# A change to a kernel

A Trainium2 kernel in raw Bass. Each change is traced through the code before it is run; then its result is given, and at the end why.

## The inputs

From the reference program:

~~~python
D_MODEL = 1024
BATCH = 1
SEQ = 512
DEPTH = 1
GRID_W = 64
Q_BLOCK = 128
ROPE_THETA = 10000.0
EPS = 1e-6
H_A = 8
QK_NOPE = 64
QK_ROPE = 32
V_DIM_A = 64
Q_LORA = 256
KV_LORA = 128
H_B = 8
KV_B = 2
HD_B = 64
D_FF = 4 * D_MODEL
PLE_DIM = 256
IN_SPLITS = [Q_LORA, KV_LORA + QK_ROPE, H_B * HD_B, KV_B * HD_B, KV_B * HD_B, D_MODEL, D_MODEL]
D_IN = sum(IN_SPLITS)
DEPTH_2 = 2
N_A_LAYERS = DEPTH_2 // 2
N_B_LAYERS = DEPTH_2 - N_A_LAYERS
GDN_HEADS = 8
GDN_DK = 128
GDN_DV = 128
GDN_QK_WIDTH = GDN_HEADS * GDN_DK
GDN_V_WIDTH = GDN_HEADS * GDN_DV
GDN_CONV = 4
GDN_CHUNK = 64
GDN_IN_WIDTH = 2 * GDN_QK_WIDTH + 2 * GDN_V_WIDTH + 2 * GDN_HEADS
FOX_HEADS = 16
FOX_HD = 64
FOX_WIDTH = FOX_HEADS * FOX_HD
FOX_QBLOCK = 128
KV_WIDTH = 2 * FOX_WIDTH + FOX_HEADS
D_FF_2 = int(math.ceil(8 * D_MODEL / 3 / 256) * 256)
RMS_EPS = 1e-6
_drawn_inputs = setup_inputs
def setup_inputs(seed=0):
    out = dict(first_inputs(seed))
    for name, value in second_inputs(seed + 1).items():
        if name != "x":
            out[name + "_2"] = value
    return out
def setup_inputs(seed=0):
    import zlib
    import numpy as np
    out = dict(_drawn_inputs(seed))
    spreads = {}
    factors = {'g_mix': 4.895, 'g_qa': 8.0, 'g_kva': 5.612, 'g_qn': 8.0, 'g_kn': 8.0, 'g_ple': 25.83}
    for name, (base, spread) in spreads.items():
        noise = np.random.default_rng([zlib.crc32(name.encode()), seed]).standard_normal(out[name].shape)
        drawn = base * np.exp(spread * noise) if base else spread * noise
        out[name] = __import__('jax').numpy.asarray(drawn.astype(out[name].dtype))
    for name, factor in factors.items():
        out[name] = (out[name] * factor).astype(out[name].dtype)
    return out
~~~

## The kernel

This version passes the check below. Parts that the changes do not touch are left out, as marked.

~~~python
import math
import numpy as np
P = 128
T = 512
TT = T // P
D = 1024
DT = D // P
EPS = 1e-6
GRID_W = 64
ROPE_THETA = 10000.0
HEADS = 8
NOPE, ROPE, DV_A = 64, 32, 64
# ... lines 13 to 27 left out
SOLVE = 32
# ... lines 29 to 82 left out
    def __init__(self, first, i=0, per_turn=0):
# ... lines 84 to 87 left out
        self.first, self.i, self.per_turn = first, i, per_turn
class Stage:
# ... lines 90 to 93 left out
    def sem(self, name):
        s = self.stack.enter_context(self.nc.semaphore(f"{self.label}_{name}"))
        self.sems.append(s)
        return s
# ... lines 98 to 117 left out
class Weights:
    def __init__(self, nc, enter, plan, packed):
# ... lines 120 to 124 left out
        self.high = enter(nc.sbuf_tensor("weights_high", [P, 2, CHUNK], f32r))
        self.low = enter(nc.sbuf_tensor("weights_low", [P, 2, CHUNK], f32r))
        self.loaded = [enter(nc.semaphore(f"weights_loaded_{s}")) for s in range(2)]
        self.high_ready = enter(nc.semaphore("weights_high_ready"))
# ... lines 129 to 138 left out
        for _, segments in plan:
# ... lines 140 to 170 left out
        if chunk.first in self.apart:
# ... lines 172 to 202 left out
        first = self.start[name] + 1
# ... lines 204 to 219 left out
def weight_plan(w):
# ... lines 221 to 226 left out
    def halves(matrix, n, at, half):
# ... lines 228 to 250 left out
    def gdn_tiles():
        first = [GH * P + 256 * i for i in range(4)] + [256 * i for i in range(4)] + [2 * GH * P + 256 * i for i in range(4)]
        features = [cols(gdn, DT, 256, fixed(at)) for at in first]
        decay = cols(gdn, DT, 2 * GH, fixed(GDN_QKV + D), 1)
        gates = [halves(gdn, T, fixed(GDN_QKV + T * side), half) for side in range(2) for half in range(2)]
        return features[:1] + [decay] + features[1:] + gates
    def fox_tiles():
# ... lines 258 to 260 left out
        values = [halves(kv, 512, fixed(D + 512 * side), half) for side in range(2) for half in range(2)]
# ... lines 262 to 280 left out
def pack_weights(plan):
    chunks, shapes = [], []
    for name, segments in plan:
        shapes.append((name, [(turns, [(kt, cols, count) for kt, cols, _, count in items]) for turns, items in segments]))
        for turns, items in segments:
            for i in range(turns):
                for kt, cols, part, _ in items:
# ... lines 288 to 302 left out
def build_program(nc, w, plan, constants, tables, out):
# ... lines 304 to 320 left out
    with ctx:
        weights = Weights(nc, enter, plan, w["weights"])
        const = enter(nc.sbuf_tensor("const", [P, N_SMALL_CONST], f32))
        gains = enter(nc.sbuf_tensor("gains", [P, N_GAINS], f32))
        conv = enter(nc.sbuf_tensor("conv", [P, N_CONV], f32))
        x = enter(nc.sbuf_tensor("x_stream", [P, DT, T], f32))
        square_sum = enter(nc.sbuf_tensor("square_sum", [P, T], f32))
        psum = enter(nc.psum_tensor("psum", [P, 8, T], f32))
        def constant(name):
            at, n = CONST_AT[name]
            return const[:, at:at + n]
        identity, ones = constant("identity"), constant("ones")
        def gain(name, tile=0):
            at = GAIN_AT[name] + tile
            return gains[:, at:at + 1]
        def product(bank, w_parts, a_parts, first, last):
            (wh, wl), (ah, al) = w_parts, a_parts
# ... lines 338 to 348 stand in the diff
            for bank, sl in columns:
                last = nc.tensor.matmul(psum[:, bank, :], wh[:, k, sl], xl, start=False, stop=k == DT - 1)
                if k == DT - 1:
                    last.then_inc(weights.products, 1)
        def block_one(gates, split):
            q_a, k_a = place("q_a", 64, [P, HEADS, T]), place("k_a", 80, [P, HEADS, T])
            v_a, qk_b, v_b = place("v_a", 96, [P, TT, HEADS * DV_A]), place("qk_b", 104, [P, 6, T]), place("v_b", 116, [P, TT, KV_B * HD_B])
            pairs = [LatentPair(n, q_a, k_a, v_a) for n in range(HEADS // 2)] + [GroupedPair(n, qk_b, v_b) for n in range(HEADS // 2)]
            front(gates, split, q_a, k_a, v_a, qk_b, v_b, pairs)
        def front(gates, split, q_a, k_a, v_a, qk_b, v_b, pairs):
# ... lines 359 to 362 left out
            factor, latent_ring = place("factor_1", 146, [P, T]), place("latent_ring", 148, [P, 2, T])
# ... lines 364 to 370 left out
            lower, upper = slice(0, HD_B), slice(HD_B, P)
# ... lines 372 to 378 left out
            with stage("front", 152) as s:
                entry = NextEntry(s, "mixer", lambda t: gain("g_mix", t), split, factor, 6, 7, squares)
                latent_stat, head_stat = s.sbuf("latent_stat", [P, 3, 2 * TT], f32), s.sbuf("head_stat", [P, 3, 6 * TT * 2], f32)
                const_in, gains_in, conv_in, table_in = [s.sem(n) for n in ("const_in", "gains_in", "conv_in", "table_in")]
                x_in = [s.sem(f"x_in_{n}") for n in range(4)]
                freed, k_read, tanh_ready = s.sem("freed"), s.sem("k_read"), s.sem("tanh_ready")
                values_turned, values_read = s.sem("values_turned"), s.sem("values_read")
                (latent_squared, latent_added, latent_summed, latent_mean, latent_root, latent_inverted, latent_spread,
                 latent_scaled, latent_high, latent_low) = [s.sem("latent_" + n) for n in (
                    "squared", "added", "summed", "mean", "root", "inverted", "spread", "scaled", "high", "low")]
                head_squared, head_summed, head_mean, head_root, head_inverted, head_spread, normed = [s.sem("head_" + n) for n in (
                    "squared", "summed", "mean", "root", "inverted", "spread", "normed")]
                swapped, scaled, turned_scaled, in_place, heads_filled = [s.sem(n) for n in (
                    "swapped", "scaled", "turned_scaled", "in_place", "heads_filled")]
# ... lines 393 to 402 left out
                with nc.Block() as block:
                    @block.sync
                    def _(sp):
# ... lines 406 to 417 left out
                    def _(pe):
# ... lines 419 to 424 left out
                        def latent_sums():
                            for tile, source, ready in ((0, squares[:, 0, :], 1), (1, turned[:, 0, :], None)):
                                if ready is not None:
                                    pe.wait_ge(latent_added, ready)
# ... lines 429 to 434 left out
                        def latent_spreads():
                            pe.wait_ge(latent_inverted, 1)
                            for tile in range(2):
                                for j in range(TT):
                                    at = TT * tile + j
                                    last = nc.tensor.transpose(psum[:, 4 + tile, j * P:(j + 1) * P],
                                                            latent_stat[:, 2, at:at + 1].broadcast_to([P, P]), identity)
# ... lines 442 to 449 left out
                        def spread_heads(n):
# ... lines 451 to 455 left out
                            for j in range(TT):
                                at = (n * TT + j) * 2
                                for half in range(2):
                                    last = nc.tensor.matmul(psum[half * HD_B:(half + 1) * HD_B, 6 + n % 2, j * P:(j + 1) * P],
                                                            head_stat[:, 2, at + half:at + half + 1].broadcast_to([P, HD_B]),
                                                            identity, start=True, stop=True)
# ... lines 462 to 530 left out
                    def _(act):
# ... lines 532 to 551 left out
                        for n in range(3):
                            target = q_split[:, 0, n, :] if n < 2 else kv_split[:, 0, :]
# ... lines 554 to 587 left out
                    def _(pool):
# ... lines 589 to 592 left out
                        for h in range(HEADS):
                            tile, buffer, _, _ = jobs[1 + h // 4]
# ... lines 595 to 601 left out
                    def _(dve):
# ... lines 603 to 607 left out
                        def rope_tile(n):
                            tile, buffer, at, scale = jobs[n]
# ... lines 610 to 715 left out
        class Attention:
# ... lines 717 to 863 left out
            def exponent(self, act, step):
# ... lines 865 to 867 left out
                for u in (2 * step, 2 * step + 1):
# ... lines 869 to 872 left out
                    nc.scalar.activation(self.prob_tiles[:, u % 6, 0:n], source, ACT.Exp, bias=self.small[:, 0, u:u + 1],
                                         scale=-1.0 if self.forget else 1.0,
                                         accum_out=self.small[:, 1, u:u + 1]).then_inc(self.exp_ready, 1)
            def store_high(self, act, step):
                pair = self.steps[step][0]
                if step % TT == TT - 1:
                    act.wait_ge(self.attended, step + 1)
                    nc.scalar.copy(self.out_split[:, 0, pair.out, :], psum[:, self.result_bank(step), :]).then_inc(self.high_ready, 1)
            def copies(self, act, step):
                n = self.keys(step)
                for u in (2 * step, 2 * step + 1):
# ... lines 884 to 886 left out
                    nc.scalar.copy(self.prob_t[:, u % 6, 0:n], psum[:, 4 + u % 2, 0:n]).then_inc(self.turned_act, 1)
# ... lines 888 to 937 left out
        def whole_tile(chunk, m, bank, split):
            high, low = weights.parts(Chunk(chunk), DT)
            sl = slice(m * P, (m + 1) * P)
            for k in range(DT):
                last = product(psum[:, bank, :], (high[:, k, sl], low[:, k, sl]),
                               (split[:, 0, k, :], split[:, 1, k, :]), k == 0, k == DT - 1)
            last.then_inc(weights.products, 1)
        class NextEntry:
            def __init__(self, s, prefix, gain_at, split, factor, sum_bank, spread_bank, squares=None, root=True):
                self.gain_at, self.split, self.factor, self.squares, self.root_taken = gain_at, split, factor, squares, root
                self.sum_bank, self.spread_bank = sum_bank, spread_bank
                self.stat = s.sbuf(prefix + "_entry_stat", [P, 4, TT], f32)
# ... lines 950 to 959 stand in the diff
                                               in1=self.split[:, 0, k, :].bitcast(f32), op0=ALU.mult,
                                               op1=ALU.subtract).then_inc(self.low_done, 1)
            def square(self, act, k):
                ring = self.squares.shape[1]
                if k > ring:
                    act.wait_ge(self.accumulated, k - ring)
                target = square_sum[:] if k == 0 else self.squares[:, k % ring, :]
                nc.scalar.activation(target, x[:, k, :], ACT.Square).then_inc(self.squared, 1)
            def accumulate(self, dve, k):
                if k == 0:
                    return
                dve.wait_ge(self.squared, k + 1)
# ... lines 972 to 975 left out
            def first_chunks(self, pe, start, banks):
                lag = 1 if start + 1 in weights.apart else 4
                for i in range(DT + lag):
                    for c, k in ((0, i), (1, i - lag)):
                        if not 0 <= k < DT or 2 * c >= len(banks):
                            continue
                        if k == 0:
                            pe.wait_ge(weights.low_ready, start + c + 1)
# ... lines 984 to 990 stand in the diff
                            last = product(psum[:, banks[2 * c + m], :], (high[:, k, sl], low[:, k, sl]),
                                           (self.split[:, 0, k, :], self.split[:, 1, k, :]), k == 0, k == DT - 1)
                            if k == DT - 1:
                                last.then_inc(weights.products, 1)
            def sum_squares(self, pe, accumulated=None):
                pe.wait_ge(self.accumulated if accumulated is None else accumulated, DT - 1)
# ... lines 997 to 1000 left out
            def spread_factor(self, pe):
                pe.wait_ge(self.inverted, 1)
                for j in range(TT):
                    last = nc.tensor.transpose(psum[:, self.spread_bank, j * P:(j + 1) * P],
                                            self.stat[:, 2, j:j + 1].broadcast_to([P, P]), identity)
                last.then_inc(self.spread, 1)
# ... lines 1007 to 1009 left out
            def copy_factor(self, act):
                act.wait_ge(self.spread, 1)
                nc.scalar.copy(self.factor[:], psum[:, self.spread_bank, :]).then_inc(self.factor_ready, 1)
# ... lines 1013 to 1022 left out
        class Merge:
            def __init__(self, s, attended, gates, merged, part):
                self.attended, self.gates, self.merged, self.part, self.start = attended, gates, merged, part, weights.start["merge"]
                self.product_read, self.summed, self.high_ready, self.low_done = [
                    s.sem(f"merge_{n}") for n in ("product_read", "summed", "high_ready", "low_done")]
            def sync(self, sp):
                weights.load_for(sp, "merge")
            def tensor(self, pe):
                for i in range(2):
                    for c in range(2):
# ... lines 1033 to 1035 left out
                        for m in range(4):
                            if i == 1:
                                pe.wait_ge(self.product_read, 4 * c + m + 1)
                            sl = slice(m * P, (m + 1) * P)
                            for k in range(4):
                                a = 4 * c + k
                                last = product(psum[:, 4 * c + m, :], (high[:, k, sl], low[:, k, sl]),
                                               (self.attended[:, 0, a, :], self.attended[:, 1, a, :]), k == 0, k == 3)
                            last.then_inc(weights.products, 1)
            def scalar(self, act):
                weights.split_high(act, Chunk(self.start + 1))
                for i in range(2):
                    weights.split_high(act, Chunk(self.start + 2 * i + 2))
                    for m in range(4):
                        act.wait_ge(self.summed, 4 * i + m + 1)
                        nc.scalar.activation(self.merged[:, 0, 4 * i + m, :], self.part[:, 0, m, :], ACT.Copy,
                                             scale=0.5).then_inc(self.high_ready, 1)
                    weights.split_high(act, Chunk(self.start + 2 * i + 3))
            def vector(self, dve):
                def gate(i, c, m):
                    chunk = self.start + 2 * i + c
                    dve.wait_ge(weights.products, weights.tiles_before[chunk] + m + 1)
                    if i == 1:
                        dve.wait_ge(self.low_done if c == 0 else self.summed, m + 1)
                    nc.vector.scalar_tensor_tensor(out=self.part[:, c, m, :], in0=self.gates[:, DT * c + 4 * i + m, :], scalar=1.0,
                                                   in1=psum[:, 4 * c + m, :], op0=ALU.add, op1=ALU.mult).then_inc(self.product_read, 1)
                def low(i, m):
                    dve.wait_ge(self.high_ready, 4 * i + m + 1)
                    nc.vector.scalar_tensor_tensor(out=self.merged[:, 1, 4 * i + m, :], in0=self.part[:, 0, m, :], scalar=0.5,
                                                   in1=self.merged[:, 0, 4 * i + m, :].bitcast(f32),
                                                   op0=ALU.mult, op1=ALU.subtract).then_inc(self.low_done, 1)
# ... lines 1067 to 1080 left out
        class MixerOut:
            def __init__(self, s, merge, entry):
                self.merge, self.entry, self.start = merge, entry, weights.start["mixer_out"]
                self.added = s.sem("mixer_added")
            def sync(self, sp):
                weights.load_for(sp, "mixer_out")
            def tensor(self, pe):
# ... lines 1088 to 1094 left out
                for t in range(2, DT):
                    if t % 2 == 0:
                        pe.wait_ge(weights.low_ready, start + t // 2 + 1)
                    if t >= 4:
                        pe.wait_ge(self.added, t - 3)
                    whole_tile(start + t // 2, t % 2, t % 4, merged)
            def scalar(self, act):
                for t in range(DT):
                    act.wait_ge(self.added, t + 1)
# ... lines 1104 to 1120 left out
        class Mlp:
            half_tiles, half_chunks = 16, 8
            out_bank = (6, 7, 4, 5, 0, 1, 2, 3)
# ... lines 1124 to 1140 left out
            def tensor(self, pe):
# ... lines 1142 to 1152 left out
                def down(half, c):
# ... lines 1154 to 1156 left out
                    for m in range(DT):
# ... lines 1158 to 1164 left out
                        sl = slice(m * P, (m + 1) * P)
# ... lines 1166 to 1211 left out
            def vector(self, dve):
                def scale(half, m):
# ... lines 1214 to 1266 left out
            def high(self, act):
                act.wait_ge(self.p_in, 16)
                for t in range(2):
                    nc.scalar.copy(self.p_split[:, 0, t, :], self.p_tiles[:, t, :]).then_inc(self.high_ready, 1)
# ... lines 1271 to 1288 left out
        class PleGate:
# ... lines 1290 to 1338 left out
            def vector(self, dve):
# ... lines 1340 to 1343 left out
                for t in range(DT + 2):
# ... lines 1345 to 1352 left out
                    if 1 <= t <= DT:
# ... lines 1354 to 1360 left out
                        nc.vector.tensor_tensor(out=x[:, t - 1, :], in0=x[:, t - 1, :], in1=self.gated[:, (t - 1) % 2, :],
                                                op=ALU.add).then_inc(self.added, 1)
# ... lines 1363 to 1367 left out
        class FinalEntry:
            sum_bank, factor_bank, residual_bank = 6, 7, 6
            def __init__(self, s, first_split, split, scratch, residual_factor):
# ... lines 1371 to 1375 left out
                (self.gains_ready, self.first_high_done, self.first_low_done, self.squared, self.gain_squared, self.accumulated,
                 self.gain_accumulated, self.summed, self.steps, self.rooted, self.inverted, self.spread, self.factor_ready,
                 self.residual_spread, self.residual_ready, self.scaled, self.high_done, self.low_done) = [s.sem(f"final_{n}") for n in (
# ... lines 1379 to 1385 left out
            def first_high(self, act, t):
                if t == 0:
                    act.wait_ge(self.gains_ready, 1)
                nc.scalar.activation(self.first_split[:, 0, t, :], x[:, t, :], ACT.Copy,
                                     scale=self.gains[:, t:t + 1]).then_inc(self.first_high_done, 1)
# ... lines 1391 to 1397 left out
            def square(self, act, t):
# ... lines 1399 to 1401 left out
                nc.scalar.activation(square_sum[:] if t == 0 else self.squares[:, t % 2, :], x[:, t, :], ACT.Square).then_inc(self.squared, 1)
                nc.scalar.activation(self.gain_sum if t == 0 else self.gain_squares[:, t % 2, :], x[:, t, :], ACT.Square,
                                     scale=gain("g_final", t)).then_inc(self.gain_squared, 1)
            def accumulate(self, dve, t):
                if t == 0:
                    return
                dve.wait_ge(self.squared, t + 1)
# ... lines 1409 to 1444 left out
            def spread_factors(self, pe):
                pe.wait_ge(self.inverted, 1)
                for j in range(TT):
                    last = nc.tensor.transpose(psum[:, self.factor_bank, j * P:(j + 1) * P],
                                            self.stat[:, 7, j:j + 1].broadcast_to([P, P]), identity)
                last.then_inc(self.spread, 1)
            def spread_residual(self, pe):
                for j in range(TT):
                    last = nc.tensor.transpose(psum[:, self.residual_bank, j * P:(j + 1) * P],
                                            self.stat[:, 6, j:j + 1].broadcast_to([P, P]), identity)
                last.then_inc(self.residual_spread, 1)
            def copy_factor(self, act):
                act.wait_ge(self.spread, 1)
                nc.scalar.copy(self.factor, psum[:, self.factor_bank, :]).then_inc(self.factor_ready, 1)
            def copy_residual_factor(self, act):
                act.wait_ge(self.residual_spread, 1)
                nc.scalar.copy(self.residual_factor, psum[:, self.residual_bank, :]).then_inc(self.residual_ready, 1)
            def high(self, act, t):
                act.wait_ge(self.scaled, t + 1)
                nc.scalar.copy(self.split[:, 0, t, :], self.ring[:, t % 4, :]).then_inc(self.high_done, 1)
            def operand(self, dve):
                dve.wait_ge(self.factor_ready, 1)
                for t in range(DT + 1):
                    if t < DT:
                        nc.vector.scalar_tensor_tensor(out=self.ring[:, t % 4, :], in0=x[:, t, :], scalar=self.gains[:, t:t + 1],
                                                       in1=self.factor, op0=ALU.mult, op1=ALU.mult).then_inc(self.scaled, 1)
                    if t >= 1:
                        dve.wait_ge(self.high_done, t)
                        nc.vector.tensor_tensor(out=self.split[:, 1, t - 1, :], in0=self.ring[:, (t - 1) % 4, :],
                                                in1=self.split[:, 0, t - 1, :].bitcast(f32), op=ALU.subtract).then_inc(self.low_done, 1)
            def residual(self, dve, t):
                if t == 0:
                    dve.wait_ge(self.residual_ready, 1)
# ... lines 1478 to 1483 stand in the diff
                self.entry, self.next_chunk, self.next_squares = following, next_chunk, next_squares
                self.squares, self.saved_tiles, self.scaled = ring[:, 0:2, :], ring[:, 2:4, :], ring[:, 4:8, :]
                self.factor = factor
                self.stat = s.sbuf(prefix + "_closing_stat", [P, 4, TT], f32)
                (self.squared, self.accumulated, self.saved, self.summed, self.mean, self.root, self.inverted) = [
                    s.sem(f"{prefix}_{n}") for n in (
                        "squared", "accumulated", "saved", "result_summed", "result_mean", "result_root", "result_inverted")]
                (self.spread, self.factor_copied, self.scaled_ready) = [
# ... lines 1492 to 1497 stand in the diff
                for j in range(TT):
# ... lines 1499 to 1506 stand in the diff
                pe.wait_ge(self.inverted, 1)
                bank = self.out_bank[1]
# ... lines 1509 to 1515 stand in the diff
                act.wait_ge(weights.products, self.last_tiles + m + 1)
# ... lines 1517 to 1534 stand in the diff
                dve.wait_ge(self.squared, m + 1)
                if m >= 2:
                    dve.wait_ge(self.accumulated, m - 1)
                nc.vector.tensor_tensor(out=square_sum[:], in0=square_sum[:], in1=self.squares[:, m % 2, :],
                                        op=ALU.add).then_inc(self.accumulated, 1)
            def factors(self, dve):
                stat = self.stat
                dve.wait_ge(self.part_summed, 1)
                part = psum[:, self.out_bank[0], 0:TT]
                if self.floor is None:
                    nc.vector.tensor_scalar(stat[:, 0, :], part, 1.0 / D, EPS, ALU.mult, ALU.add).then_inc(self.part_mean, 1)
                else:
                    nc.vector.scalar_tensor_tensor(out=stat[:, 0, :], in0=part, scalar=1.0 / D, in1=self.floor,
                                                   op0=ALU.mult, op1=ALU.add).then_inc(self.part_mean, 1)
                dve.wait_ge(self.part_mean, 1)
                dve.wait_ge(self.summed, 1)
                nc.vector.scalar_tensor_tensor(out=stat[:, 0, :], in0=psum[:, self.out_bank[1], 0:TT], scalar=1.0 / D, in1=stat[:, 0, :],
                                               op0=ALU.mult, op1=ALU.add).then_inc(self.mean, 1)
                dve.wait_ge(self.root, 1)
# ... lines 1554 to 1564 stand in the diff
                                            op=ALU.mult).then_inc(self.scaled_ready, 1)
# ... lines 1566 to 1577 stand in the diff
                    self.add(dve, m, self.added)
                for m in (DT - 2, DT - 1):
                    self.entry.low(dve, m)
                for m in range(1, DT):
                    dve.wait_ge(self.next_squared, m + 1)
                    if m >= 2:
                        dve.wait_ge(self.next_summed, m - 1)
                    nc.vector.tensor_tensor(out=square_sum[:], in0=square_sum[:], in1=self.next_squares[:, m, :],
                                            op=ALU.add).then_inc(self.next_summed, 1)
        class TokenClosing:
            def __init__(self, s, banks, last_tiles, floor, turned_x, end_gain, results, junk):
                self.banks, self.last_tiles, self.floor = banks, last_tiles, floor
                self.turned_x, self.end_gain, self.results, self.junk = turned_x, end_gain, results, junk
                self.stat = s.sbuf("end_stat", [P, 5, 2 * TT], f32)
                (self.gain_in, self.x_turned, self.x_kept, self.squared, self.half_mean, self.mean, self.rooted, self.inverted,
                 self.scaled, self.added, self.stored) = [s.sem("end_" + n) for n in (
                    "gain_in", "x_turned", "x_kept", "squared", "half_mean", "mean", "rooted", "inverted", "scaled", "added", "stored")]
            def turn_x(self, pe, j):
                if j >= 1:
                    pe.wait_ge(self.x_kept, j)
                for m in range(DT):
                    last = nc.tensor.transpose(psum[:, 6 + m // 4, m % 4 * P:(m % 4 + 1) * P], x[:, m, j * P:(j + 1) * P], identity)
                last.then_inc(self.x_turned, 1)
            def keep_x(self, act, j):
                act.wait_ge(self.x_turned, j + 1)
                nc.scalar.copy(self.turned_x[:, j, :].rearrange("p (b c) -> p b c", b=2), psum[:, 6:8, :]).then_inc(self.x_kept, 1)
# ... lines 1604 to 1606 left out
            def store(self, sp):
                for j in range(TT):
                    for half in range(2):
                        sp.wait_ge(self.added, 2 * j + half + 1)
# ... lines 1611 to 1614 left out
            def scalar(self, act):
# ... lines 1616 to 1618 left out
                for j in range(TT):
                    for half in range(2):
                        n = 2 * j + half
                        act.wait_ge(weights.products, self.last_tiles + n + 1)
                        if n >= 2:
                            act.wait_ge(self.squared, n - 1)
                        nc.scalar.activation(self.junk[:, half, :], psum[:, self.banks[n], :], ACT.Square,
                                             accum_out=self.stat[:, 0, n:n + 1]).then_inc(self.squared, 1)
# ... lines 1627 to 1629 left out
            def vector(self, dve):
                stat = self.stat
                def gained(n):
                    dve.wait_ge(self.squared, n + 1)
                    nc.vector.tensor_tensor(out=self.results[:, n, :], in0=psum[:, self.banks[n], :],
                                            in1=self.end_gain[:, n % 2 * T:(n % 2 + 1) * T], op=ALU.mult).then_inc(self.scaled, 1)
                def part_of_mean(n, before, done):
                    dve.wait_ge(self.squared, n + 1)
                    nc.vector.scalar_tensor_tensor(out=stat[:, 1, n:n + 1], in0=stat[:, 0, n:n + 1], scalar=1.0 / D, in1=before,
                                                   op0=ALU.mult, op1=ALU.add).then_inc(done, 1)
                def close(j):
# ... lines 1641 to 1643 left out
                    for half in range(2):
                        n = 2 * j + half
                        dve.wait_ge(self.scaled, n + 1)
                        nc.vector.scalar_tensor_tensor(out=self.results[:, n, :], in0=self.results[:, n, :], scalar=stat[:, 3, j:j + 1],
                                                       in1=self.turned_x[:, j, half * T:(half + 1) * T], op0=ALU.mult,
                                                       op1=ALU.add).then_inc(self.added, 1)
# ... lines 1650 to 1660 left out
        class Projection:
# ... lines 1662 to 1666 left out
            def tensor(self, pe):
                start, split, before, out_bank = self.start, self.split, self.before, self.closing.out_bank
# ... lines 1669 to 1674 left out
                for k in range(DT):
                    if before is not None:
                        before.wait_tile(pe, k)
                    for m in range(2):
                        sl = slice(m * P, (m + 1) * P)
# ... lines 1680 to 1710 left out
        class GatedFeedForward:
# ... lines 1712 to 1725 left out
            def tensor(self, pe):
# ... lines 1727 to 1744 left out
                for c in range(self.down_chunks):
# ... lines 1746 to 1748 left out
                    for m in range(DT):
# ... lines 1750 to 1756 left out
                        for k in range(2):
                            first, end = c == k == 0, c == self.down_chunks - 1 and k == 1
                            if self.by_tokens:
                                j, half = m // 2, m % 2
                                token, sl = slice(j * P, (j + 1) * P), slice(half * T, (half + 1) * T)
                                last = product(psum[:, self.closing.banks[m], :], [hidden[:, n, 2 * c + k, token] for n in range(2)],
                                               (high[:, k, sl], low[:, k, sl]), first, end)
                            else:
                                sl = slice(m * P, (m + 1) * P)
# ... lines 1766 to 1834 left out
        def copy_to(target, scale=None):
# ... lines 1836 to 1840 left out
        def gdn_project(ahead_of, split, qkv, z2, lower, columns, scratch, kept, spare, inverses):
# ... lines 1842 to 1860 left out
            with stage("gdn_in", 133) as s:
# ... lines 1862 to 1883 left out
                ba_ready, ba_turned, first_scaled = s.sem("ba_ready"), s.sem("ba_turned"), s.sem("first_scaled")
# ... lines 1885 to 1896 left out
                with nc.Block() as block:
                    @block.sync
                    def _(sp_):
# ... lines 1900 to 1952 left out
                    def _(pe):
# ... lines 1954 to 2054 left out
                    def _(act):
# ... lines 2056 to 2068 left out
                        for o in range(n_tiles):
# ... lines 2070 to 2075 left out
                            nc.scalar.activation(mixed[:, o % 2, :], psum[:, bank_of(o), :], ACT.Copy,
                                                 scale=conv[:, tile + 3 * n_tiles:tile + 3 * n_tiles + 1]).then_inc(tap_done, 1)
# ... lines 2078 to 2113 left out
                    def _(pool):
# ... lines 2115 to 2128 left out
                    def _(dve):
# ... lines 2130 to 2158 left out
                        def solve(j):
# ... lines 2160 to 2166 left out
                            rest, done = SOLVE - 1 - j, j + 1
# ... lines 2168 to 2273 left out
        class GdnChain:
            def __init__(self, s, qkv, z2, lower, columns, kept, spare, inverses, split):
                NH = TT * GH
                to_rows, _, _, _, inverse_in, rows_out = kept
# ... lines 2278 to 2311 left out
                def tensor(pe):
# ... lines 2313 to 2407 left out
                    def outputs(n):
                        for half in range(2):
# ... lines 2410 to 2414 left out
                            for i, h in enumerate(half_heads[half]):
                                target = psum[:, b, i * P:(i + 1) * P]
# ... lines 2417 to 2555 left out
                def vector(dve):
# ... lines 2557 to 2585 left out
                    def level5(n):
                        for p, name in ((0, "u5"), (0, "t5"), (1, "u5")):
# ... lines 2588 to 2591 left out
                            target = inverse_t[rows, n, :, z:z + SOLVE] if name == "u5" else inverse[rows, n, :, 0:SOLVE]
# ... lines 2593 to 2732 left out
        class ForgetIn:
            def __init__(self, s, entry, before, query_gain, query_split, keys, queries, values, minus_c, minus_c_in, rows):
# ... lines 2735 to 2739 left out
                self.kept = nc.dram_tensor("minus_c_rows", (FOX_HEADS, T), f32, kind="Internal").ap()
# ... lines 2741 to 2806 left out
            def values_out(self, act, side, j):
                act.wait_ge(weights.products, self.value_done(side, j))
                nc.scalar.activation(self.values[:, j, side * T:(side + 1) * T], psum[:, self.value_banks[side][j], :], ACT.Copy,
                                     scale=self.entry.stat[:, 2, j:j + 1]).then_inc(self.values_read, 1)
# ... lines 2811 to 2813 left out
            def scalar(self, act):
                start, entry = self.start, self.entry
                weights.split_high(act, Chunk(start + 2))
                for k in range(DT):
                    nc.scalar.activation(self.query_split[:, 0, k, :], x[:, k, :], ACT.Copy,
                                         scale=self.query_gain(k)).then_inc(self.query_high, 1)
# ... lines 2820 to 2888 left out
        gates, split = place("gates", 0, [P, 2 * DT, T]), place("split", 32, [P, 2, DT, T], f32r)
# ... lines 2890 to 2899 left out
        columns, scratch = place("gdn_kept_columns", 120, [P, 8, TT * GH]), place("gdn_scratch", 121, [P, 6, T])
# ... lines 2901 to 2903 left out
        late, factor = place("late_squares", 136, [P, DT, T]), place("factor2", 152, [P, T])
# ... lines 2905 to 2948 left out
        kept = [nc.dram_tensor(name, shape, f32, kind="Internal").ap() for name, shape in (
            ("gdn_rows", (2, TT * GH, P)), ("gdn_blocks", (4, TT, GH, SOLVE, SOLVE)),
            ("gdn_inverse", (4, TT, GH, SOLVE, SOLVE)), ("gdn_inverse_t", (4, TT, GH, SOLVE, SOLVE)))]
        kept.append(enter(nc.semaphore("gdn_inverse_in")))
        kept.append(enter(nc.semaphore("gdn_rows_out")))
# ... lines 2954 to 2959 left out
        def projection(s, label, layer, entry, operand, before=None):
# ... lines 2961 to 2964 left out
        def feed_forward(s, layer, entry, before, following=None, next_chunk=None, next_squares=None):
            label = f"ffn{layer}"
            banks, last_tiles = (6, 7, 2, 3, 4, 5, 0, 1), weights.tiles_before[weights.end(label) - 1]
# ... lines 2968 to 2977 left out
        with stage("mixed", 154) as s:
# ... lines 2979 to 2990 left out
            with nc.Block() as block:
                @block.tensor
                def _(pe):
# ... lines 2994 to 3003 left out
                def _(sp):
# ... lines 3005 to 3013 left out
                def _(pool):
# ... lines 3015 to 3017 left out
                def _(act):
# ... lines 3019 to 3028 left out
                def _(dve):
# ... lines 3030 to 3068 left out
~~~

## The check

Each version is built for the chip and then run in the instruction-level simulator with its race detector on. The run must end, and the outputs must be finite and agree with the reference within bounds. A version can fail by a data race, a semaphore race, a deadlock, NaN or inf, wrong values, a read of memory that it has not written, or a refusal by the build. The simulator fills memory that was never written with NaN and refuses most reads of bytes that still belong to an earlier tile.

## Change 1, to the kernel above

~~~diff
--- before.py
+++ after.py
@@ -338,11 +338,17 @@
             nc.tensor.matmul(bank, wh, ah, start=first, stop=False)
             nc.tensor.matmul(bank, wh, al, start=False, stop=False)
             return nc.tensor.matmul(bank, wl, ah, start=False, stop=last)
-        def product_by_parts(pe, k, banks, w_parts, x_parts, high_done, low_done):
+        def product_by_parts(pe, k, banks, w_parts, x_parts, high_done, low_done, first_half=None):
             (wh, wl), (xh, xl) = w_parts, x_parts
             columns = [(bank, slice(m * P, (m + 1) * P)) for m, bank in enumerate(banks)]
+            halves = ((first_half, slice(0, T // 2)), (high_done, slice(T // 2, T))) if k == 0 and first_half is not None else ()
+            for ready, tokens in halves:
+                pe.wait_ge(ready, 1)
+                for bank, sl in columns:
+                    nc.tensor.matmul(psum[:, bank, tokens], wh[:, k, sl], xh[:, tokens], start=True, stop=False)
+                    nc.tensor.matmul(psum[:, bank, tokens], wl[:, k, sl], xh[:, tokens], start=False, stop=False)
             pe.wait_ge(high_done, k + 1)
-            for bank, sl in columns:
+            for bank, sl in () if halves else columns:
                 nc.tensor.matmul(psum[:, bank, :], wh[:, k, sl], xh, start=k == 0, stop=False)
                 nc.tensor.matmul(psum[:, bank, :], wl[:, k, sl], xh, start=False, stop=False)
             pe.wait_ge(low_done, k + 1)
@@ -950,10 +956,14 @@
                 (self.high_done, self.low_done, self.summed, self.mean, self.rooted, self.inverted, self.spread,
                  self.factor_ready) = [s.sem(f"{prefix}_entry_{n}") for n in (
                     "high_done", "low_done", "summed", "mean", "rooted", "inverted", "spread", "factor_ready")]
+                self.first_half = None
                 if squares is not None:
                     self.squared, self.accumulated = s.sem(prefix + "_entry_squared"), s.sem(prefix + "_entry_accumulated")
             def high(self, act, k):
                 nc.scalar.activation(self.split[:, 0, k, :], x[:, k, :], ACT.Copy, scale=self.gain_at(k)).then_inc(self.high_done, 1)
+            def first_high(self, act, half):
+                tokens, done = slice(half * T // 2, (half + 1) * T // 2), (self.first_half, self.high_done)[half]
+                nc.scalar.activation(self.split[:, 0, 0, tokens], x[:, 0, tokens], ACT.Copy, scale=self.gain_at(0)).then_inc(done, 1)
             def low(self, dve, k):
                 dve.wait_ge(self.high_done, k + 1)
                 nc.vector.scalar_tensor_tensor(out=self.split[:, 1, k, :], in0=x[:, k, :], scalar=self.gain_at(k),
@@ -984,7 +994,7 @@
                         high, low = weights.parts(Chunk(start + c), DT)
                         if c == 0:
                             product_by_parts(pe, k, banks[0:2], (high, low), (self.split[:, 0, k, :], self.split[:, 1, k, :]),
-                                             self.high_done, self.low_done)
+                                             self.high_done, self.low_done, self.first_half)
                             continue
                         for m in range(2):
                             sl = slice(m * P, (m + 1) * P)
@@ -1478,6 +1488,7 @@
                 nc.vector.scalar_tensor_tensor(out=x[:, t, :], in0=x[:, t, :], scalar=gain("g_final", t), in1=self.residual_factor,
                                                op0=ALU.mult, op1=ALU.mult)
         class Closing:
+            halves = (slice(0, T // 2), slice(T // 2, T))
             def __init__(self, s, prefix, gain_after, out_bank, last_tiles, ring, factor, following,
                          next_chunk, next_squares, floor=None):
                 self.gain_after, self.out_bank, self.last_tiles, self.floor = gain_after, out_bank, last_tiles, floor
@@ -1492,6 +1503,8 @@
                     s.sem(f"{prefix}_{n}") for n in ("result_spread", "factor_copied", "scaled_ready")]
                 self.added, self.next_squared, self.next_summed, self.part_summed, self.part_mean = [
                     s.sem(f"{prefix}_{n}") for n in ("added", "next_squared", "next_summed", "part_summed", "part_mean")]
+                self.first_scaled, self.first_added, self.entry.first_half = [
+                    s.sem(f"{prefix}_{n}") for n in ("first_scaled", "first_added", "first_half")]
             def tensor(self, pe):
                 pe.wait_ge(self.saved, 1)
                 pe.wait_ge(self.accumulated, DT - 2)
@@ -1499,8 +1512,8 @@
                     last = nc.tensor.matmul(psum[:, self.out_bank[0], j:j + 1], square_sum[:, j * P:(j + 1) * P], ones, start=True, stop=True)
                 last.then_inc(self.part_summed, 1)
                 pe.wait_ge(self.saved, 2)
-                pe.wait_ge(self.squared, DT)
                 for j in range(TT):
+                    pe.wait_ge(self.squared, DT + j // 2)
                     last = nc.tensor.matmul(psum[:, self.out_bank[1], j:j + 1], self.squares[:, (DT - 1) % 2, j * P:(j + 1) * P], ones,
                                             start=True, stop=True)
                 last.then_inc(self.summed, 1)
@@ -1509,7 +1522,8 @@
                 for j in range(TT):
                     last = nc.tensor.transpose(psum[:, bank, j * P:(j + 1) * P], self.stat[:, 2, j:j + 1].broadcast_to([P, P]),
                                             identity)
-                last.then_inc(self.spread, 1)
+                    if j % 2:
+                        last.then_inc(self.spread, 1)
             def load_roots(self, act):
                 nc.scalar.activation(self.stat[:, 3, 0:1], ones, ACT.Sqrt)
             def square(self, act, m):
@@ -1517,18 +1531,24 @@
                 if m >= 3:
                     act.wait_ge(self.accumulated, m - 2)
                 target = square_sum[:] if m == 0 else self.squares[:, m % 2, :]
-                nc.scalar.activation(target, psum[:, self.out_bank[m], :], ACT.Square).then_inc(self.squared, 1)
+                for tokens in self.halves if m == DT - 1 else (slice(0, T),):
+                    nc.scalar.activation(target[:, tokens], psum[:, self.out_bank[m], tokens], ACT.Square).then_inc(self.squared, 1)
                 if m < 2:
                     nc.scalar.activation(self.saved_tiles[:, m, :], psum[:, self.out_bank[m], :], ACT.Copy,
                                          scale=self.gain_after(m)).then_inc(self.saved, 1)
             def scalar(self, act):
                 act.wait_ge(self.mean, 1)
                 nc.scalar.activation(self.stat[:, 1, :], self.stat[:, 0, :], ACT.Sqrt).then_inc(self.root, 1)
-                act.wait_ge(self.scaled_ready, 1)
+                act.wait_ge(self.first_scaled, 2)
+                act.wait_ge(self.first_added, 1)
+                self.entry.first_high(act, 0)
                 nc.scalar.copy(self.factor[:], psum[:, self.out_bank[1], :]).then_inc(self.factor_copied, 1)
                 for m in range(DT):
                     act.wait_ge(self.added, m + 1)
-                    self.entry.high(act, m)
+                    if m == 0:
+                        self.entry.first_high(act, 1)
+                    else:
+                        self.entry.high(act, m)
                     target = square_sum[:] if m == 0 else self.next_squares[:, m, :]
                     nc.scalar.activation(target, x[:, m, :], ACT.Square).then_inc(self.next_squared, 1)
             def accumulate(self, dve, m):
@@ -1554,11 +1574,6 @@
                 nc.vector.reciprocal(stat[:, 2, :], stat[:, 1, :]).then_inc(self.inverted, 1)
             def scale(self, dve, m):
                 target = self.scaled[:, m % 4, :]
-                if m == 0:
-                    dve.wait_ge(self.spread, 1)
-                    nc.vector.tensor_tensor(out=target, in0=self.saved_tiles[:, m, :], in1=psum[:, self.out_bank[1], :],
-                                            op=ALU.mult).then_inc(self.scaled_ready, 1)
-                    return
                 if m == 1:
                     dve.wait_ge(self.factor_copied, 1)
                     nc.vector.tensor_tensor(out=target, in0=self.saved_tiles[:, m, :], in1=self.factor[:],
@@ -1566,12 +1581,24 @@
                     return
                 nc.vector.scalar_tensor_tensor(out=target, in0=psum[:, self.out_bank[m], :], scalar=self.gain_after(m),
                                                in1=self.factor[:], op0=ALU.mult, op1=ALU.mult).then_inc(self.scaled_ready, 1)
+            def first(self, dve, half):
+                tokens, target = self.halves[half], self.scaled[:, 0, self.halves[half]]
+                dve.wait_ge(self.spread, half + 1)
+                nc.vector.tensor_tensor(out=target, in0=self.saved_tiles[:, 0, tokens], in1=psum[:, self.out_bank[1], tokens],
+                                        op=ALU.mult).then_inc(self.first_scaled, 1)
+            def first_add(self, dve, half):
+                tokens, added = self.halves[half], (self.first_added, self.added)[half]
+                dve.wait_ge(self.first_scaled, half + 1)
+                nc.vector.tensor_tensor(out=x[:, 0, tokens], in0=x[:, 0, tokens], in1=self.scaled[:, 0, tokens], op=ALU.add).then_inc(added, 1)
             def add(self, dve, m, added):
-                dve.wait_ge(self.scaled_ready, m + 1)
+                dve.wait_ge(self.scaled_ready, m)
                 nc.vector.tensor_tensor(out=x[:, m, :], in0=x[:, m, :], in1=self.scaled[:, m % 4, :], op=ALU.add).then_inc(added, 1)
             def vector(self, dve):
                 self.factors(dve)
-                for m in range(DT):
+                for half in range(2):
+                    self.first(dve, half)
+                    self.first_add(dve, half)
+                for m in range(1, DT):
                     self.scale(dve, m)
                     if m >= 2:
                         self.entry.low(dve, m - 2)
~~~

### Trace

**Step 1, the hunks.**
- `product_by_parts`: new `first_half`. At k == 0 the `wh`/`wl` by `xh` products run in two token halves, columns 0:256 and 256:512 of each bank, each half with its own `start`.
- `NextEntry`: `first_half = None`, and `first_high(act, half)` writing `split[:, 0, 0, tokens]`.
- `first_chunks`: passes `self.first_half`.
- `Closing.__init__`: semaphores `first_scaled`, `first_added`, and `entry.first_half`.
- `Closing.tensor`: `squared` waits of `DT + j // 2`; `spread` incremented at j = 1 and j = 3.
- `square`: the last tile in two halves.
- `scalar`: new waits, `first_high` in two calls.
- `scale`, `first`, `first_add`, `add`, `vector`: tile 0 in halves on the Vector engine; `scaled_ready` no longer counts tile 0.

**Step 2, the last square.** For m = 0..6 `squared` rises by one each, to 7. For m = 7 it rises to 8 and then 9. The PE waits are 8, 8, 9, 9 for j = 0..3. Columns 0:256 of `squares[:, 1, :]` are written by the eighth increment and columns 256:512 by the ninth. The matmuls read j*128 to (j+1)*128, so j = 0, 1 need 8 and j = 2, 3 need 9. Slot 1 was last used by m = 5, and `accumulated` >= 5 is awaited before m = 7 writes. `accumulate(m)` waits m + 1, at most 7 for m = 6, and the PE awaits `accumulated` 6. The counts agree.

**Step 3, counts for tile 0.** `spread` reaches 1 then 2. `first(0)` awaits 1, `first_add(0)` awaits `first_scaled` 1, `first(1)` awaits `spread` 2, `first_add(1)` awaits `first_scaled` 2. Increments of `added`: `first_add(1)` gives 1, then `add(m)` for m = 1..7 gives 2..8. ACT awaits m + 1, which matches. `scaled_ready` is 1 after `scale(1)`, 4 after `scale(4)`, 7 after `scale(7)`; `add` awaits m. These match too. `scale(4)` reuses slot 0 of `scaled`, after both `first_add` reads.

**Step 4, can it hang?** ACT awaits `first_scaled` 2 and `first_added` 1. Both come from Vector instructions that need only `spread` 2. `scale(1)` awaits `factor_copied`, which ACT issues directly after `first_high(act, 0)`. No cycle appears.

**Step 5, the split operand.** `first_high(0)` reads `x[:, 0, 0:256]` after `first_added` 1, while `first_add(1)` may write columns 256:512; these are disjoint. `first_high(1)` comes after `added` 1. `low(0)` waits only on `high_done` 1 but reads both halves. The first half was written by an earlier ACT instruction; the Trainium skill calls that queue strict FIFO, and the increment belongs to the later instruction. The wait is one step removed, but this gives no strong finding. The PE waits both semaphores explicitly.

**Step 6, does anyone share the spread bank?** `bank = self.out_bank[1]`, which is 7 for the feed-forward. After j = 1 the PE increments `spread` and goes on with j = 2 and j = 3 into columns 256:512 of bank 7. `first(0)` passes `wait_ge(self.spread, 1)` and reads `psum[:, self.out_bank[1], 0:256]`. The bytes are disjoint, but the bank and all four quadrants are the same, and no wait separates the read from the two transposes. The Trainium skill's PSUM page says a PE write and a Vector read in one bank and quadrant at once raise a collision, even at disjoint columns. This is a hazard that depends on overlap in time. Whether the race detector works by bytes or by bank is not visible here. The ACT copy of that bank waits `first_scaled` 2, so it meets neither the PE nor the Vector read.

**Step 7, the halved product.** Is `first_half` set where it matters? `self.entry.first_half` is assigned in `Closing.__init__`, and `first_chunks` passes it for c == 0, so `halves` has two items at k == 0. With `banks = [b0, b1]` the PE order is:
1. await `first_half` 1; b0[0:256] `wh`, start=True; b0[0:256] `wl`, start=False; the same for b1.
2. await `high_done` 1; b0[256:512] `wh`, start=True; b0[256:512] `wl`, start=False; the same for b1.
3. `for bank, sl in () if halves else columns` runs zero trips.
4. await `low_done` 1; `matmul(psum[:, bank, :], wh[:, k, sl], xl, start=False, ...)` over all 512 columns.

Are the bits of b0[0:256] still set at item 4? After item 1 they are set, and the data holds wh·xh + wl·xh. Item 2 has `start=True` on b0. By the same page, `first_mm` clears the written-bits of the whole 2 KiB bank in the quadrants written, whichever bytes are addressed. The output has 128 partitions, so all four quadrants are cleared. Then only columns 256:512 are set again. The data of 0:256 stays, with clear bits.

In item 4, columns 256:512 accumulate, while columns 0:256 are overwritten with wh·xl. The k = 0 high product for tokens 0..255 is lost. For k = 1 the bits are set everywhere, so k = 1..7 add normally and nothing restores the lost term.

**Step 8, size of the loss.** The surviving k = 0 term is wh·xl, the small rounding residue. Missing is one of eight contraction tiles, for 256 output features and half the tokens, in each layer entered through a `Closing`. By the PSUM page, on a chip the values remain finite: item 4 writes real numbers and nothing unwritten is read. An error of this size, roughly a third of a typical random sum, cannot be hidden by a tolerance fit for split fp32 products. It happens on every schedule, since PE matmuls complete in program order.

**Step 9, remaining places.** The new operands are SBUF or PSUM slices with at most one PSUM input, legal for Vector and ACT. 256-column moving operands are within 512. `scale` at m = 1 still follows `factor_copied`. New semaphores number three per `Closing`; the total in use is not printable from the shown lines. The bodies of `MixerOut` and `Mlp` left out are not needed for the finding.

**Step 10, weighing.** Two faults stand. The spread bank read beside running transposes comes earlier in the program, but needs overlap and a detector that counts banks. The second `start=True` in the same bank is certain on every schedule and drops a partial sum. The forecast is finite, wrong values, with a PSUM bank conflict as the alternative.

Verdict before the run: it gives wrong values (chance of passing: 6 in 100).

### Result

The version failed with a data race.

~~~text
PsumBankConflict: PSUM bank conflict (core 0): DVE READ(psum) and the earlier PE WRITE(psum) both use PSUM bank 1, partitions 0-31, and nothing orders them: the earlier instruction is PE instruction #5100 and engine DVE is only synchronized with PE instructions through #5098.
Prior Instruction I-9292 :  PE Matmult out=[dt.float32@psum_set+896:[[4096, 128], [1, 128]]] in=[dt.float32@const_set:[[259, 128], [1, 128]], dt.float32@mixed_gdn_out_closing_stat_set+11:[[16, 128], [0, 128]]] start_tensor_calc=True stop_tensor_calc=True is_transpose=True tile_size=(128, 128) tile_position=(0, 0)  update:S[mixed_gdn_out_result_spread]++1
Current Instruction I-16239 : DVE TensorTensor wait:S[mixed_gdn_out_result_spread]>=1 out=[dt.float32@ring2_set+2048:[[4096, 128], [1, 256]]] in=[dt.float32@ring2_set+1024:[[4096, 128], [1, 256]], dt.float32@psum_set+512:[[4096, 128], [1, 256]]] op=AluOpType.mult  update:S[mixed_gdn_out_first_scaled]++1
~~~

## Trying a fix

Step 6 found it: PE transpose #5100 writes bank 1 from column 384, DVE reads from 0 and is ordered only through #5098. One `spread` increment must follow all transposes. Step 7's second `start=True` and the factor copy, overtaken by `first_half`, are mended too.

~~~diff
--- before.py
+++ after.py
@@ -346,5 +346,5 @@
                 pe.wait_ge(ready, 1)
                 for bank, sl in columns:
-                    nc.tensor.matmul(psum[:, bank, tokens], wh[:, k, sl], xh[:, tokens], start=True, stop=False)
+                    nc.tensor.matmul(psum[:, bank, tokens], wh[:, k, sl], xh[:, tokens], start=ready is first_half, stop=False)
                     nc.tensor.matmul(psum[:, bank, tokens], wl[:, k, sl], xh[:, tokens], start=False, stop=False)
             pe.wait_ge(high_done, k + 1)
@@ -1523,6 +1523,5 @@
                     last = nc.tensor.transpose(psum[:, bank, j * P:(j + 1) * P], self.stat[:, 2, j:j + 1].broadcast_to([P, P]),
                                             identity)
-                    if j % 2:
-                        last.then_inc(self.spread, 1)
+                last.then_inc(self.spread, 1)
             def load_roots(self, act):
                 nc.scalar.activation(self.stat[:, 3, 0:1], ones, ACT.Sqrt)
@@ -1541,7 +1540,7 @@
                 nc.scalar.activation(self.stat[:, 1, :], self.stat[:, 0, :], ACT.Sqrt).then_inc(self.root, 1)
                 act.wait_ge(self.first_scaled, 2)
+                nc.scalar.copy(self.factor[:], psum[:, self.out_bank[1], :]).then_inc(self.factor_copied, 1)
                 act.wait_ge(self.first_added, 1)
                 self.entry.first_high(act, 0)
-                nc.scalar.copy(self.factor[:], psum[:, self.out_bank[1], :]).then_inc(self.factor_copied, 1)
                 for m in range(DT):
                     act.wait_ge(self.added, m + 1)
@@ -1584,5 +1583,5 @@
             def first(self, dve, half):
                 tokens, target = self.halves[half], self.scaled[:, 0, self.halves[half]]
-                dve.wait_ge(self.spread, half + 1)
+                dve.wait_ge(self.spread, 1)
                 nc.vector.tensor_tensor(out=target, in0=self.saved_tiles[:, 0, tokens], in1=psum[:, self.out_bank[1], tokens],
                                         op=ALU.mult).then_inc(self.first_scaled, 1)
~~~

`spread` now follows the last transpose, so no Vector read meets one. The factor copy precedes `first_half`, so the next product cannot enter that bank early. With one start per bank, columns 256:512 find clear bits and are overwritten, and the low product adds to both halves. The token halves remain elsewhere. The risk is a left-out wait on `squared` or a left-out caller of the changed methods; a pass is likely. Chance of passing: 85 in 100.

The patched version passed the check.

The run confirms that the patched version passes; it was not run on a chip. The patch cures the bank conflict but gives up `first(0)` beside the last two transposes. "must follow all transposes" is too strong: a second bank with its own ordered reads would do. The copy's move rests on left-out lines, the banks given to `first_chunks`, and holds back `first_high(act, 0)`. No run tested it or the `start` line alone.

## Why change 1 failed

The rule that decides is one bank and quadrant for two engines, not bytes; the Trainium skill's PSUM page states it. In the kernel before the change a single `last.then_inc(self.spread, 1)` after the loop protected the read.

A chip would be exposed too: the skill page measures a collision error and mostly wrong reads when such accesses overlap, disjoint columns included.

The trace in hindsight. Step 10 went wrong. Step 6 had the exact pair, then left open "Whether the race detector works by bytes or by bank", although the skill page that it cites states the rule by bank and quadrant; the list of failures in the check names a data race, and says nothing of banks. Step 10 also says that the conflict "needs overlap"; to be reported it did not, since missing order is enough. It lies in `Closing`, before the next entry's `first_chunks` can read its operand, so it is met before the halved product.

Step 7's fault is real by the skill page, though no run showed it: the second `start=True` clears the written-bits of columns 0:256. The patched version does not have it; it uses `start=ready is first_half`.

Step 6 clears the ACT copy of the bank against the transposes and the Vector reads only. It does not weigh the next product, which `first_half` released before that copy; whether the two share a bank rests on left-out lines. It also names bank 7 for the feed-forward only; the reported closing uses bank 1. Step 8's "roughly a third" rests on one lost tile of eight, for 256 features and half the tokens, and is an estimate.

To carry over. When a completion increment is moved earlier inside a run of PE writes to one PSUM bank, check that no other engine released by it touches that bank and quadrant before the last write, even at other columns. When a bank's product is split by columns and an earlier part still has terms to add, no later part may use `start=True` in the same quadrants.
